# A change to a kernel

A Trainium2 kernel in Tile. Each change is traced through the code before it is run; then its result is given, and at the end why.

## The inputs

From the reference program:

~~~python
D_MODEL = 1024
BATCH = 1
SEQ = 256
DEPTH = 2
CHUNK = 64
N_A_LAYERS = max(1, DEPTH // 2)
N_B_LAYERS = DEPTH - N_A_LAYERS
GLA_HEADS = 4
GLA_DK = D_MODEL // 2 // GLA_HEADS
GLA_DV = D_MODEL // GLA_HEADS
GLA_GATE_RANK = 16
GLA_GATE_TAU = 16.0
GLA_HK = GLA_HEADS * GLA_DK
GLA_HV = GLA_HEADS * GLA_DV
GLA_IN = 2 * GLA_HK + 2 * GLA_HV + GLA_GATE_RANK
DIFF_HEADS = 8
DIFF_DH = D_MODEL // (2 * DIFF_HEADS)
DIFF_DV = 2 * DIFF_DH
DIFF_QK = DIFF_HEADS * DIFF_DH
Q_BLOCK = 128
REL_BUCKETS = 32
REL_MAX_DIST = 128
MOE_GROUPS = 4
MOE_EXPERTS_PER_GROUP = 4
MOE_EXPERTS = MOE_GROUPS * MOE_EXPERTS_PER_GROUP
MOE_TOPK = 2
MOE_FF = D_MODEL // 2
DEEPNORM_ALPHA = (2.0 * DEPTH) ** 0.25
DEEPNORM_BETA = (8.0 * DEPTH) ** -0.25
LN_EPS = 1e-5
NEG_INF = -1e30
D_CONV = 256
CONV_GROUPS = 4
CONV_WIDTH = 3
D_GMLP = 256
GMLP_HEADS = 4
GMLP_HEAD_DIM = D_GMLP // GMLP_HEADS
GMLP_CHUNK = 128
HEAD_DIM = 64
NSA_HEADS = 8
NSA_KV_HEADS = 2
NSA_GROUP = NSA_HEADS // NSA_KV_HEADS
def setup_inputs(seed=0):
    out = dict(first_inputs(seed))
    for name, value in second_inputs(seed + 1).items():
        if name != "x":
            out[name + "_2"] = value
    return out
def setup_inputs(seed=0):
    import zlib
    import numpy as np
    out = dict(_drawn_inputs(seed))
    spreads = {}
    factors = {'b_lam_k1': 8.0, 'b_lam_q2': 8.0, 'b_g_sub': 3.939, 'ck_b1_2': 2.935}
    for name, (base, spread) in spreads.items():
        noise = np.random.default_rng([zlib.crc32(name.encode()), seed]).standard_normal(out[name].shape)
        drawn = base * np.exp(spread * noise) if base else spread * noise
        out[name] = jnp.asarray(drawn.astype(out[name].dtype))
    for name, factor in factors.items():
        out[name] = (out[name] * factor).astype(out[name].dtype)
    return out
~~~

## The kernel

This version passes the check below. Parts that the changes do not touch are left out, as marked.

~~~python
import math
from contextlib import ExitStack
import concourse.bass as bass
import concourse.tile as tile
from concourse import mybir
from concourse.masks import make_identity
from concourse._compat import with_exitstack
F32 = mybir.dt.float32
F32R = mybir.dt.float32r
I32 = mybir.dt.int32
AF = mybir.ActivationFunctionType
ALU = mybir.AluOpType
AX = mybir.AxisListType.X
PSUM = bass.MemoryType.PSUM
DRAM = bass.MemoryType.DRAM
P = 128
T = 256
D = 1024
NK = D // P
# ... lines 20 to 23 left out
UNIT = 2048
# ... lines 25 to 36 left out
def block_kernel(ctx: ExitStack, tc: tile.TileContext, A: dict, out: bass.AP, stop=None, cap=CAP):
    nc = tc.nc
    V, S, G, PE = nc.vector, nc.scalar, nc.gpsimd, nc.tensor
    def pool(stack, **kw):
        return stack.enter_context(tc.tile_pool(**kw))
    def phase_pool(stack, name, bufs=1):
        return pool(stack, name=name, bufs=bufs, reuse_waits="tile")
    const = pool(ctx, name="const", bufs=1)
    stream = pool(ctx, name="stream", bufs=1)
    base = pool(ctx, name="base", bufs=1)
    tiny = pool(ctx, name="tiny", bufs=2)
    psum = pool(ctx, name="psum", bufs=2, space=PSUM)
    dram = pool(ctx, name="dram", bufs=1, space=DRAM)
    uid = [0]
    def nm(s):
        uid[0] += 1
        return f"{s}_{uid[0]}"
    def ps(tag):
        return psum.tile([P, 512], F32, tag=tag, name=nm(tag), bufs=4 if tag == "acc" else 2)
    next_unit = [0]
    behind = []
    def unit():
        u = next_unit[0]
        next_unit[0] += 1
        if u == 0:
            r = first
        else:
            r = stream.tile([P, UNIT], F32, tag="raw", name=f"raw{u}", bufs=RAW)
# ... lines 65 to 77 stand in the diff
        PE.matmul(o, ll, rh, start=False, stop=stop)
    def split(hi, lo, src):
        return [S.copy(hi, src), V.tensor_tensor(lo, src, hi, op=ALU.subtract)]
    def row_bcast(eng, dst, src, offset, n):
        eng.dma_start(dst, bass.AP(tensor=src.tensor, offset=src.offset + offset, ap=[[0, dst.shape[0]], [1, n]]))
    x32 = base.tile([P, NK, T], F32, tag="x32", name="x32_0")
    first = stream.tile([P, UNIT], F32, tag="raw", name="raw0", bufs=RAW)
    for q in range(2):
        nc.sync.dma_start(x32[:, q * 4:q * 4 + 4, :], A["xT"][:, q * 4:q * 4 + 4, :])
        nc.sync.dma_start(first[:, q * 1024:q * 1024 + 1024], A["wts"][0][:, q * 1024:q * 1024 + 1024])
    ident = const.tile([P, P], F32, name="ident")
    make_identity(nc, ident)
    io = const.tile([P, P], F32, name="io")
    G.iota(io, pattern=[[1, P]], base=1, channel_multiplier=0, allow_small_or_imprecise_dtypes=True)
    jp = const.tile([P, P], F32, name="jp")
    G.iota(jp, pattern=[[1, P]], base=0, channel_multiplier=-1, allow_small_or_imprecise_dtypes=True)
    mhalf = const.tile([P, 8], F32, name="mhalf")
    G.memset(mhalf, -0.5)
    rev = const.tile([P, 4], F32, name="rev")
    for i in range(4):
        G.memset(rev[:, i:i + 1], 4.0 - i)
    upper = const.tile([P, P], F32, name="upper")
    V.tensor_scalar(upper, jp, 0.0, None, op0=ALU.is_gt)
    ones = const.tile([P, P], F32, name="ones")
    G.memset(ones, 1.0)
    lower64 = const.tile([P, P], F32, name="lower64")
    V.tensor_scalar(lower64, jp, 0.0, None, op0=ALU.is_lt)
# ... lines 105 to 110 left out
    V.tensor_scalar(mask_ge, jp, 0.0, None, op0=ALU.is_ge)
# ... lines 112 to 115 left out
    for qb in range(2):
        G.iota(cmp_end[:, qb], pattern=[[16, 15]], base=31 - qb * P, channel_multiplier=-1,
               allow_small_or_imprecise_dtypes=True)
    cmp_neg = const.tile([P, 2, 15], F32, name="cmp_neg")
    V.tensor_scalar(cmp_neg, cmp_end, 0.0, NEG, op0=ALU.is_gt, op1=ALU.mult)
    cmp_01 = const.tile([P, 2, 15], F32, name="cmp_01")
    V.tensor_scalar(cmp_01, cmp_end, 0.0, None, op0=ALU.is_le)
    base_e = const.tile([P, 4], F32, name="base_e")
    G.memset(base_e, math.e)
    def load_router(layer):
        rw = const.tile([P, NK, 20], F32, tag="route_w", name=nm("route_w"))
        rb = const.tile([P, 20], F32, tag="route_b", name=nm("route_b"))
        tc.keep_in_program_order(S.dma_start(rw, A["route_w"][layer]))
        row_bcast(S, rb, A["route_b"], layer * 20, 20)
        return rw, rb
    def rsqrt(dst, var, n):
        t = tiny.tile([P, 4], F32, tag="rs", name=nm("rs"), bufs=4)
        V.tensor_scalar(t[:, :n], var, EPS, None, op0=ALU.add)
        G.tensor_tensor(dst, t[:, :n], mhalf[:, :n], op=ALU.pow)
    ax = base.tile([P, 2, D], F32, name="ax")
    def new_pair():
        return (base.tile([P, NK, T], F32R, tag="xh", name=nm("xh")),
                base.tile([P, NK, T], F32R, tag="xl", name=nm("xl")))
    ln_idx = [0]
    def load_gb():
        i = ln_idx[0]
        ln_idx[0] += 1
        gb = base.tile([P, 2, D], F32, tag="gb", name=nm("gb"))
        row_bcast(S, gb.rearrange("p a b -> p (a b)"), A["lnp"], i * 2 * D, 2 * D)
        return gb
# ... lines 146 to 152 stand in the diff
            r = ax[:, tb, :]
            if self.accs is not None:
                for h in range(2):
                    sl = slice(h * 512, (h + 1) * 512)
                    V.scalar_tensor_tensor(r[:, sl], self.accs[tb][h], self.scale, r[:, sl],
                                           op0=ALU.mult, op1=ALU.add)
            st = tiny.tile([P, 2, 6], F32, tag="bst", name=nm("bst"))
            mv = tiny.tile([P, 2], F32, tag="mv", name=nm("mv"))
            rs = tiny.tile([P, 1], F32, tag="rstd", name=nm("rstd"))
            for h in range(2):
                V.bn_stats(st[:, h, :], r[:, h * 512:(h + 1) * 512])
            V.bn_aggr(mv, st.rearrange("p a b -> p (a b)"))
            rsqrt(rs, mv[:, 1:2], 1)
# ... lines 166 to 172 stand in the diff
                pt = ps("acc")
                for i in range(4):
                    k = q * 4 + i
                    PE.transpose(pt[:, i * P:(i + 1) * P], r[:, k * P:(k + 1) * P], ident)
                last = put((slice(None), slice(q * 4, q * 4 + 4), slice(tb * P, tb * P + P)),
                    pt.rearrange("p (a b) -> p a b", a=4))
            return last
    def ln_to_T(ln):
        pair = new_pair()
        def step(tb):
            r = ln.rows(tb)
            with tc.high_priority():
                behind[:] = ln.transposed(tb, r, lambda sl, p: split(pair[0][sl], pair[1][sl], p))
            S.mul(r, r, ALPHA)
        return pair, step
    def check_stop(name):
        if stop == name:
            for tb in range(2):
                nc.sync.dma_start(out[0, tb * P:(tb + 1) * P, :], ax[:, tb, :])
            raise Stop()
    def mm_B(o, x, u, cb, tb=None):
        wh, wl = u
        ts_ = slice(0, T) if tb is None else slice(tb * P, tb * P + P)
        for k in range(NK):
            s = slice(k * 256 + cb * P, k * 256 + cb * P + P)
            mm3(o[:, ts_], wh[:, s], wl[:, s], x[0][:, k, ts_], x[1][:, k, ts_], k == 0, k == NK - 1)
    def mm_A(o, x, u, tb, half=None):
        wh, wl = u
        ts_ = slice(tb * P, tb * P + P)
        n = 256 if half is None else 512
        for kk in range(UNIT // n):
            k = kk + (4 * half if half else 0)
            s = slice(kk * n, kk * n + n)
            mm3(o[:, :n], x[0][:, k, ts_], x[1][:, k, ts_], wh[:, s], wl[:, s], k == 0, k == NK - 1)
    def out_proj(y, us, tb, accs):
        ts_ = slice(tb * P, tb * P + P)
        for n, (wh, wl) in enumerate(us):
            for kb in range(2):
                k = n * 2 + kb
                for h in range(2):
                    s = slice(kb * 1024 + h * 512, kb * 1024 + h * 512 + 512)
                    mm3(accs[h], y[0][:, k, ts_], y[1][:, k, ts_], wh[:, s], wl[:, s], k == 0, k == NK - 1)
    def rows_to_T(r, y, tb, k0, nk, tags):
        for q in range(0, nk, 4):
# ... lines 217 to 220 left out
            sl = (slice(None), slice(k0 + q, k0 + q + n), slice(tb * P, tb * P + P))
            split(y[0][sl], y[1][sl], pt[:, :n * P].rearrange("p (a b) -> p a b", a=n))
    def gla():
        with ExitStack() as st:
            c = phase_pool(st, "gla")
            w = phase_pool(st, "glaw", 2)
            x = new_pair()
            for q in range(4):
                sl = (slice(None), slice(q * 2, q * 2 + 2), slice(None))
                split(x[0][sl], x[1][sl], x32[sl])
# ... lines 231 to 239 left out
            pk = [ps("acc"), ps("acc")]
# ... lines 241 to 243 left out
            pl = ps("ma")
            for k in range(NK):
                PE.matmul(pl[:16, :T], wlr[:, k, :], x32[:, k, :], start=k == 0, stop=k == NK - 1)
            S.copy(lrT[0:16, :], pl[:16, :T])
            v = c.tile([P, 2, D], F32, name="v")
            def values(h):
                us = [unit(), unit()]
                po = [ps("ma"), ps("mb")]
# ... lines 252 to 258 left out
            y = c.tile([P, 2, D], F32, name="y")
            zs = y[:, 0, :].rearrange("p (a b) -> p a b", a=2)
            t = y[:, 1, :].rearrange("p (a b) -> p a b", a=2)
            for tb in range(2):
                z = ps("acc")
# ... lines 264 to 271 left out
            for tb in range(2):
                after = ps("acc")
# ... lines 274 to 277 left out
            pd = ps("acc")
# ... lines 279 to 286 left out
            for i in range(2):
                u = unit()
                for cb in range(2):
                    o = ps(("ma", "mb")[cb])
# ... lines 291 to 293 left out
            tc.keep_in_program_order(S.dma_start(ax, A["x"].rearrange("o (t p) d -> p (o t) d", p=P)))
            for tb in range(2):
                S.mul(ax[:, tb, :], ax[:, tb, :], ALPHA)
            gn = c.tile([P, D], F32, name="gn")
            row_bcast(S, gn, A["a_g_norm"], 0, D)
            gb = load_gb()
            sg = c.tile([P, 2, D], F32, name="sg")
# ... lines 301 to 303 left out
            def norm(tb):
                ss = tiny.tile([P, 4], F32, tag="ss", name=nm("ss"))
                rs = tiny.tile([P, 4], F32, tag="rs4", name=nm("rs4"))
                for h in range(4):
                    sl = slice((h % 2) * 256, (h % 2) * 256 + 256)
                    scr = w.tile([P, 256], F32, tag="scr", name=nm("scr"))
                    S.activation(scr, po[tb][h // 2][:, sl], AF.Square, scale=1.0 / 16.0, accum_out=ss[:, h:h + 1])
                rsqrt(rs, ss, 4)
                V.tensor_tensor(sg[:, tb, :], sg[:, tb, :], gn, op=ALU.mult)
                for h in range(4):
                    sl = slice((h % 2) * 256, (h % 2) * 256 + 256)
                    V.scalar_tensor_tensor(y[:, tb, h * 256:(h + 1) * 256], po[tb][h // 2][:, sl], rs[:, h:h + 1],
                                           sg[:, tb, h * 256:(h + 1) * 256], op0=ALU.mult, op1=ALU.mult)
            for ch in range(4):
                tb, half = divmod(ch, 2)
                pt = slice(half * 64, half * 64 + 64)
                if half == 0:
                    po[tb] = [ps("acc"), ps("acc")]
                cur = w.tile([P, 4, 256], F32, tag="state", name=nm("state"))
                for hp in range(2):
                    pkv = ps(("ma", "mb")[hp])
# ... lines 325 to 330 left out
                    else:
                        for i in range(2):
                            h = hp * 2 + i
                            V.scalar_tensor_tensor(cur[:, h, :], prev[:, h, :], dec[:, h, ch:ch + 1],
                                                   pkv[:, i * 256:(i + 1) * 256], op0=ALU.mult, op1=ALU.add)
                o = ps("acc")
# ... lines 337 to 340 left out
                    PE.matmul(po[tb][h // 2][pt, (h % 2) * 256:(h % 2) * 256 + 256],
                              qT[:, h, ch * 64:(ch + 1) * 64], cur[:, h, :], start=True, stop=True)
                prev = cur
                if half == 1:
                    norm(tb)
            yT = new_pair()
            us = [unit() for _ in range(4)]
            accs = []
            for tb in range(2):
                rows_to_T(y[:, tb, :], yT, tb, 0, NK, ("ma", "mb"))
                accs.append([ps("acc"), ps("acc")])
                out_proj(yT, us, tb, accs[tb])
            return LN(gb, accs), scratch, router
    def moe(layer, ln, wr, rb):
        XX = new_pair()
        xT = base.tile([P, NK, T], F32, tag="x32", name=nm("x32"))
        Xr = [[t[:, tb * 4:(tb + 1) * 4, :].rearrange("p a b -> p (a b)") for tb in range(2)] for t in XX]
        with ExitStack() as st:
            c = phase_pool(st, f"moe{layer}")
            w = phase_pool(st, f"moew{layer}", 2)
            sel_iota = io
            if cap != P:
                sel_iota = c.tile([P, P], F32, name="sel_iota")
                V.tensor_copy(sel_iota, io)
                V.memset(sel_iota[:, cap:], -1.0)
            oh = c.tile([P, 2, 4], F32, name="oh")
# ... lines 367 to 372 stand in the diff
                V.tensor_tensor(eq, eq, rev, op=ALU.mult)
                V.reduce_max(m, eq, axis=AX)
                V.tensor_scalar(eq, eq, m, None, op0=ALU.is_equal)
            routed = {}
            def route(tb):
                pl = ps("ma")
                for k in range(NK):
                    PE.matmul(pl[:, :20], xT[:, k, tb * P:(tb + 1) * P], wr[:, k, :], start=k == 0, stop=k == NK - 1)
                lg = c.tile([P, 20], F32, name=nm("lg"))
                V.tensor_tensor(lg, pl[:, :20], rb, op=ALU.add)
                gmax = c.tile([P, 1], F32, name=nm("gmax"))
                V.reduce_max(gmax, lg[:, 0:4], axis=AX)
                first_max(oh[:, tb, :], lg[:, 0:4], gmax)
                pp = ps("mb")
                for t in range(tb + 1):
                    PE.matmul(pp[:, 0:4], upper if t == tb else ones, oh[:, t, :], start=t == 0, stop=t == tb)
                V.scalar_tensor_tensor(posp[:, tb, :], pp[:, 0:4], 1.0, oh[:, tb, :], op0=ALU.add, op1=ALU.mult)
                routed[tb] = (lg, gmax)
            def slots(tb, g):
                return V.tensor_scalar(Pm[:, tb, g, :], sel_iota, posp[:, tb, g:g + 1], None, op0=ALU.is_equal)
            def weigh(tb):
                lg, gmax = routed[tb]
                def t4(s):
                    return c.tile([P, 4], F32, name=nm(s))
                def t1(s):
                    return c.tile([P, 1], F32, name=nm(s))
                o = oh[:, tb, :]
                ge, gs, es, pr, tmp = t4("ge"), t1("gs"), t4("es"), t4("pr"), c.tile([P, 4, 4], F32, name=nm("tmp"))
                V.tensor_scalar(ge, lg[:, 0:4], gmax, None, op0=ALU.subtract)
                V.tensor_tensor(tmp, lg[:, 4:20].rearrange("p (g e) -> p g e", g=4),
                                o[:, :, None].to_broadcast([P, 4, 4]), op=ALU.mult)
                V.reduce_sum(es, tmp.rearrange("p g e -> p e g"), axis=AX)
                emax, ss = t1("emax"), t1("es_s")
                V.reduce_max(emax, es, axis=AX)
                V.tensor_scalar(pr, es, emax, None, op0=ALU.subtract)
                for a, t in ((ge, gs), (pr, ss)):
                    G.tensor_tensor(a, base_e, a, op=ALU.pow)
                    V.reduce_sum(t, a, axis=AX)
                    V.reciprocal(t, t)
                V.tensor_scalar(pr, pr, ss, None, op0=ALU.mult)
                m1, m2, oh1, oh2, pr2 = t1("m1"), t1("m2"), t4("oh1"), t4("oh2"), t4("pr2")
                V.reduce_max(m1, pr, axis=AX)
                first_max(oh1, pr, m1)
                V.scalar_tensor_tensor(pr2, oh1, -2.0, pr, op0=ALU.mult, op1=ALU.add)
                V.reduce_max(m2, pr2, axis=AX)
                first_max(oh2, pr2, m2)
                V.tensor_tensor(oh1, oh1, oh2, op=ALU.add)
                V.tensor_tensor(m1, m1, m2, op=ALU.add)
                V.reciprocal(m1, m1)
                V.tensor_tensor(gs, gs, m1, op=ALU.mult)
                V.tensor_tensor(pr, pr, oh1, op=ALU.mult)
# ... lines 424 to 448 stand in the diff
                                PE.matmul(p[:, j * P:(j + 1) * P], Xr[i][tb][:, k * P:(k + 1) * P], Pg(tb),
                                          start=tb == 0, stop=tb == 1)
                        dst = res[i][:, q * 4:q * 4 + 4, :].rearrange("p a b -> p (a b)")
                        if i == 0:
                            S.copy(dst, p)
# ... lines 454 to 471 stand in the diff
                    PE.transpose(p[:, i * P:(i + 1) * P], h[:, i * P:(i + 1) * P], ident)
                return hidden_parts(p)
# ... lines 474 to 481 stand in the diff
                    ycur[0] = [ps("acc"), ps("acc")]
                for n in range(2):
                    dh, dl = unit()
                    for fb in range(2):
                        f = n * 2 + fb
                        for half in range(2):
# ... lines 488 to 495 stand in the diff
                    wh, wl = us[half] if us else unit()
                    for kk in range(4):
                        k = half * 4 + kk
                        s = slice(kk * 512, kk * 512 + 512)
                        mm3(o, xg[0][:, k, :], xg[1][:, k, :], wh[:, s], wl[:, s], k == 0, k == NK - 1)
                return o
            def prepare(g):
                Pg = lambda tb: Pm[:, tb, g, :]
                if g:
                    for tb in range(2):
                        slots(tb, g)
                return gather(Pg), Pg
            u0 = [unit(), unit()]
            for tb in range(2):
                with tc.high_priority():
                    r = ln.rows(tb)
                    act = ln.transposed(tb, r, lambda sl, p: S.copy(xT[sl], p))
                    route(tb)
                    behind[:] = [act, slots(tb, 0)]
                split(Xr[0][tb], Xr[1][tb], r)
            gb = load_gb()
            nxt = prepare(0)
            pend = None
            for e in range(16):
                g = e // 4
                if e % 4 == 0:
                    xg, Pg = nxt
                pg_ = GU(xg, "ma", None if e else u0)
                if e == 0:
# ... lines 525 to 530 stand in the diff
                if pend:
                    hT = hidden_T(pend[1])
                sgt = w.tile([P, 512], F32, tag="sg", name=nm("sg"))
                S.activation(sgt, pg_, AF.Silu)
                pu_ = GU(xg, "mb")
                h = w.tile([P, 512], F32, tag="h", name=nm("h"))
                V.scalar_tensor_tensor(h, sgt, cs[:, e % 4:e % 4 + 1], pu_, op0=ALU.mult, op1=ALU.mult)
                if pend:
                    down(pend[0], *hT, pend[2])
# ... lines 540 to 554 stand in the diff
                    Pf = c.tile([P, 2, P], F32R, tag="Pf", name=nm("Pf"))
                    io2 = w.tile([P, P], F32, tag="h", name=nm("io2"))
                    V.tensor_scalar(io2, io, float(cap), None, op0=ALU.add)
# ... lines 558 to 566 stand in the diff
                    for e in range(g * 4, g * 4 + 4):
                        gu = []
                        for which in range(2):
                            o = ps(("ma", "mb")[which])
                            src = (A["moe_w_gate"], A["moe_w_up"])[which]
                            for k in range(NK):
                                wt = c.tile([P, D], F32, tag="wt", name=nm("wt"))
                                nc.sync.dma_start(wt[:, :512], src[layer, e, k * P:(k + 1) * P, :])
                                PE.matmul(o, x32g[:, k, :], wt[:, :512], start=k == 0, stop=k == NK - 1)
                            gu.append(o)
                        sgt = w.tile([P, 512], F32, tag="sg", name=nm("sg"))
                        S.activation(sgt, gu[0], AF.Silu)
                        h = w.tile([P, 512], F32, tag="h", name=nm("h"))
                        V.scalar_tensor_tensor(h, sgt, cs[:, e % 4:e % 4 + 1], gu[1], op0=ALU.mult, op1=ALU.mult)
                        p = ps("ma")
                        for i in range(4):
                            PE.transpose(p[:, i * P:(i + 1) * P], h[:, i * P:(i + 1) * P], ident)
                        hT = w.tile([P, 4, P], F32, tag="sg", name=nm("hTf"))
                        V.tensor_copy(hT.rearrange("p a b -> p (a b)"), p)
                        for f in range(4):
                            wt = c.tile([P, D], F32, tag="wt", name=nm("wt"))
                            nc.sync.dma_start(wt, A["moe_w_down"][layer, e, f * P:(f + 1) * P, :])
# ... lines 589 to 596 stand in the diff
        tab, oneh = c[:, 0:8], c[:, 512:896]
        tabb = c[:, 1024:2048].rearrange("p (h q) -> p h q", h=8)
        tc.keep_in_program_order(S.dma_start(tab, A["rel_table"]))
        S.dma_start(oneh, A["buckets"])
        V.tensor_copy(tabb, tab[:, :, None].to_broadcast([32, 8, P]))
        for half in range(2):
            rr = base.tile([P, 4, 384], F32, tag="x32", name=nm("rr"))
            for i in range(4):
                p = ps(("ma", "mb")[i % 2])
                PE.matmul(p[:, :384], tabb[:, half * 4 + i, :], oneh, start=True, stop=True)
                S.copy(rr[:, i, :], p[:, :384])
            S.dma_start(scratch[:, half * 4:half * 4 + 4, :], rr)
        return scratch
    def diff(scratch, ln):
        x, ln_step = ln_to_T(ln)
        with ExitStack() as st:
            c = phase_pool(st, "diff")
            w = phase_pool(st, "diffw", 2)
            Tb = c.tile([P, 8, 256], F32, name="Tb")
            S.dma_start(Tb, bass.AP(tensor=scratch.tensor, offset=scratch.offset + 127,
                                    ap=[[8 * 384 - 1, P], [384, 8], [1, 256]]))
            V.memset(Tb[0:64, :, 192:256], NEG)
            lm = c.tile([P, 4, 64], F32, name="lm")
            for i, n in enumerate(("b_lam_q1", "b_lam_k1", "b_lam_q2", "b_lam_k2")):
                row_bcast(S, lm[:, i, :], A[n], 0, 64)
            lsum = c.tile([P, 2], F32, name="lsum")
# ... lines 623 to 629 left out
            V.tensor_scalar(lam, lam, LAMBDA_INIT, None, op0=ALU.add)
# ... lines 631 to 635 left out
            v = c.tile([P, 2, D], F32, name="v")
            def proj_v(h, lead=None):
                us = [unit(), unit()]
                for tb in range(2):
                    if lead:
                        lead(tb)
                    o = ps("acc")
# ... lines 643 to 646 left out
            def proj_qk(i, j, cb, u):
                o = ps("acc")
# ... lines 649 to 655 left out
            def scores(h, qb):
                blk, off = divmod(h, 2)
                hs = slice(off * 64, off * 64 + 64)
# ... lines 659 to 663 left out
                p = ps("ma")
# ... lines 665 to 667 left out
                for i in range(2):
                    V.scalar_tensor_tensor(pr[:, i, :nk], p[:, i * 256:i * 256 + nk], 0.125, bias,
                                           op0=ALU.mult, op1=ALU.add)
                V.reduce_max(mx, pr[:, :, :nk], axis=AX)
# ... lines 672 to 681 left out
            def weights_T(h, qb):
                pr = prs.pop((h, qb))
                pt = ps("mb")
# ... lines 685 to 693 left out
            def fill_v(tb):
                if tb == 0:
                    held["v"] = [unit(), unit()]
                o = ps("acc")
# ... lines 698 to 702 left out
            gb = load_gb()
# ... lines 704 to 714 left out
            accs = []
            for qb in range(2):
                pos_ = [ps("ma"), ps("mb")]
# ... lines 718 to 721 left out
                for hq in range(2):
                    ss = tiny.tile([P, 4], F32, tag="ss", name=nm("ss"))
                    rs = tiny.tile([P, 4], F32, tag="rs4", name=nm("rs4"))
# ... lines 725 to 728 left out
                    rsqrt(rs, ss, 4)
                    for i in range(4):
                        h = hq * 4 + i
                        V.scalar_tensor_tensor(y[:, qb, h * P:(h + 1) * P], pos_[hq][:, i * P:(i + 1) * P],
                                               rs[:, i:i + 1], gsub, op0=ALU.mult, op1=ALU.mult)
                rows_to_T(y[:, qb, :], yT, qb, 0, NK, ("acc",))
                accs.append([ps("acc"), ps("acc")])
                out_proj(yT, us, qb, accs[qb])
            return LN(gb, accs), router
    def ffn(ln):
        x, ln_step = ln_to_T(ln)
        with ExitStack() as st:
            w = phase_pool(st, "ffn", 2)
            nf = 2 * FF_PAIRS
            def h_pair(f):
                return (w.tile([P, T], F32R, tag="hh", name=nm("hh"), bufs=4),
                        w.tile([P, T], F32R, tag="hl", name=nm("hl"), bufs=4))
            def down(f, hT, dw, tb):
                fb = f % 2
                for h in range(2):
                    s = slice(fb * 1024 + h * 512, fb * 1024 + h * 512 + 512)
                    mm3(accs[tb][h], hT[0][:, tb * P:(tb + 1) * P], hT[1][:, tb * P:(tb + 1) * P],
                        dw[0][:, s], dw[1][:, s], f == 0, f == nf - 1)
            def rows_gu(ug, uu, tb):
                pg, pu = ps("ma"), ps("mb")
# ... lines 754 to 760 left out
            def rows_T(h, hTs, tb, tag):
                pt = ps(tag)
                ts_ = slice(tb * P, tb * P + P)
                for fb in range(2):
                    PE.transpose(pt[:, fb * P:(fb + 1) * P], h[:, fb * P:(fb + 1) * P], ident)
                for fb in range(2):
                    split(hTs[fb][0][:, ts_], hTs[fb][1][:, ts_], pt[:, fb * P:(fb + 1) * P])
            ug, uu = unit(), unit()
            hs = []
            for tb in range(2):
                ln_step(tb)
                hs.append(rows_gu(ug, uu, tb))
            gb = load_gb()
            accs = [[ps("acc") for _ in range(2)] for _ in range(2)]
            hTs = [h_pair(0), h_pair(1)]
            dw = unit()
            for tb in range(2):
                rows_T(hs[tb], hTs, tb, ("ma", "mb")[tb])
            todo = [(fb, hTs[fb], dw) for fb in range(2)]
            for pair in range(1, FF_PAIRS - 1):
                ug, uu = unit(), unit()
                dw = None
                for fb in range(2):
                    f = pair * 2 + fb
                    pg, pu = ps("ma"), ps("mb")
# ... lines 786 to 791 left out
                    hT = h_pair(f)
                    split(hT[0], hT[1], h)
                    if dw is None:
                        dw = unit()
                    todo.append((f, hT, dw))
                    while len(todo) > 1:
                        a = todo.pop(0)
                        for tb in range(2):
                            down(*a, tb)
# ... lines 801 to 804 left out
            for tb in range(2):
                h = rows_gu(ug, uu, tb)
                while todo:
                    a = todo.pop(0)
                    for t in range(2):
                        down(*a, t)
                rows_T(h, hTs, tb, ("ma", "mb")[tb])
                for fb in range(2):
                    down(f + fb, hTs[fb], dw, tb)
            return LN(gb, accs, 0.5)
    def mixer(l, ln):
        x, ln_step = ln_to_T(ln)
        with ExitStack() as st:
            c = phase_pool(st, f"mix{l}")
            w = phase_pool(st, f"mixw{l}", 2)
            w1 = []
            for i in range(2):
                w1.append(base.tile([P, 16, P], F32, tag=("x32", "gb")[i], name=nm("w1")))
# ... lines 823 to 832 left out
            split(glw[0][:, :, 0:24], glw[1][:, :, 0:24], wgl)
# ... lines 834 to 845 left out
            for tb in range(2):
                ln_step(tb)
                o = ps("ma")
                mm_A(o, x, uv, tb)
                S.copy(vv[:, tb, :], o[:, :256])
                o = ps("mb")
# ... lines 852 to 856 left out
            for i in range(2):
                o = ps(("ma", "mb")[i])
# ... lines 859 to 867 left out
                kxs.append(kx)
# ... lines 869 to 871 left out
            for i in range(2):
                o = ps("acc")
                mm_B(o, x, uu, i)
                S.activation(uT[:, i, :], o[:, :T], AF.Gelu_apprx_tanh)
                p = ps("acc")
# ... lines 877 to 879 left out
                V.tensor_tensor(b1, p[:, 30:31], pcol[:, 32 + i:33 + i], op=ALU.add)
                hci = c.tile([P, 30], F32, name=f"hc{i}")
                S.activation(hci, p[:, :30], AF.Gelu_apprx_tanh, bias=b1)
                hc.append(hci)
            gt = c.tile([P, 2, 8, 3], F32, name="gt")
            p = ps("acc")
# ... lines 886 to 889 left out
            p = ps("acc")
            for tb in range(2):
                PE.transpose(p[:, tb * 32:(tb + 1) * 32], gT[:, tb * P:(tb + 1) * P], ident[0:32, 0:32])
            V.tensor_scalar(gt.rearrange("p t h b -> p t (h b)"),
                            p[:, :64].rearrange("p (t e) -> p t e", t=2)[:, :, 0:24], 0.5, 0.5,
                            op0=ALU.mult, op1=ALU.add)
            for tb in range(2):
                bst = tiny.tile([P, 6], F32, tag="bst1", name=nm("bst1"))
                mv = tiny.tile([P, 2], F32, tag="mv", name=nm("mv"))
                rs = tiny.tile([P, 1], F32, tag="rstd", name=nm("rstd"))
                V.bn_stats(bst, vg[:, tb, :])
                V.bn_aggr(mv, bst)
                rsqrt(rs, mv[:, 1:2], 1)
                V.scalar_tensor_tensor(vg[:, tb, :], vg[:, tb, :], mv[:, 0:1], gmb[:, 0, :],
                                       op0=ALU.subtract, op1=ALU.mult)
                V.scalar_tensor_tensor(vg[:, tb, :], vg[:, tb, :], rs, gmb[:, 1, :], op0=ALU.mult, op1=ALU.add)
            kT = c.tile([P, 2, T], F32, name="kT")
            u = unit()
            for cb in range(2):
                o = ps("acc")
# ... lines 910 to 912 left out
            p = ps("ma")
# ... lines 914 to 918 left out
            p = ps("mb")
# ... lines 920 to 926 left out
            for i in range(2):
                u = unit()
                for cb in range(2):
                    o = ps("acc")
# ... lines 931 to 935 left out
            def fill_conv(i, cb):
                if cb == 0:
                    held["u"] = unit()
                o = ps("acc")
# ... lines 940 to 942 left out
            def fill_gmlp():
                for hp in range(2):
                    p = ps("acc")
# ... lines 946 to 950 left out
                    V.tensor_tensor(yb[:, hp, :].rearrange("p (c q) -> p c q", c=2),
                                    p[:, :T].rearrange("p (c q) -> p c q", c=2),
                                    bsb[:, hp, None, :].to_broadcast([P, 2, P]), op=ALU.add)
# ... lines 954 to 957 left out
            def cmp_scores(qb):
# ... lines 959 to 961 left out
                for g in range(2):
                    pc = ps("ma")
                    for r in range(4):
                        PE.matmul(pc[:, r * 15:r * 15 + 15], qT[g * 64:(g + 1) * 64, r, qb * P:(qb + 1) * P],
                                  kcT[g * 64:(g + 1) * 64, :], start=True, stop=True)
                    V.scalar_tensor_tensor(sc[:, g * 4:g * 4 + 4, :],
                                           pc[:, :60].rearrange("p (a b) -> p a b", a=4), 0.125,
                                           cmp_neg[:, qb, None, :].to_broadcast([P, 4, 15]),
                                           op0=ALU.mult, op1=ALU.add)
                m8 = tiny.tile([P, 8], F32, tag="m8", name=nm("m8"))
                V.reduce_max(m8, sc, axis=AX)
# ... lines 973 to 975 left out
                V.reduce_sum(s8, sc, axis=AX)
# ... lines 977 to 981 left out
            def cmp_T(cp):
                pt = ps("mb")
# ... lines 984 to 993 left out
            def scores(n):
# ... lines 995 to 1001 left out
                p = ps("ma")
# ... lines 1003 to 1005 left out
                V.scalar_tensor_tensor(pr3, p.rearrange("p (a b) -> p a b", a=per), 0.125,
                                       mask_causal[:, None, 256 - nk:].to_broadcast([P, per, nk]),
                                       op0=ALU.mult, op1=ALU.add)
                V.reduce_max(mx[:, :per], pr3, axis=AX)
# ... lines 1010 to 1017 left out
            def weights_T(n):
                pr = prs.pop(n)
                pt = ps("mb")
# ... lines 1021 to 1026 left out
            def values(n):
# ... lines 1028 to 1030 left out
                if qb not in oacc:
                    oacc[qb] = ps("acc")
# ... lines 1033 to 1042 left out
            orow = base.tile([P, 2, 512], F32, tag="x32", name=nm("orow"))
            gb = load_gb()
            mix = {}
            def rows_out(qb):
                S.copy(orow[:, qb, :], oacc[qb])
                rows_to_T(orow[:, qb, :], mix["yT"], qb, 4, 4, ("mb",))
            def convolve():
# ... lines 1050 to 1052 left out
                for cb in range(2):
                    cw = lambda i: pcol[:, 34 + cb * 3 + i:35 + cb * 3 + i]
                    V.tensor_scalar(ya[:, cb, :], ha[:, cb, :], cw(2), None, op0=ALU.mult)
                    V.scalar_tensor_tensor(ya[:, cb, 1:], ha[:, cb, :T - 1], cw(1), ya[:, cb, 1:],
                                           op0=ALU.mult, op1=ALU.add)
                    V.scalar_tensor_tensor(ya[:, cb, 2:], ha[:, cb, :T - 2], cw(0), ya[:, cb, 2:],
                                           op0=ALU.mult, op1=ALU.add)
                V.tensor_tensor(ya, ya, ba, op=ALU.mult)
                yT = mix["yT"] = new_pair()
                split(yT[0][:, 0:2, :], yT[1][:, 0:2, :], ya)
                split(yT[0][:, 2:4, :], yT[1][:, 2:4, :], yb)
            cps = [cmp_scores(0)]
            NS = len(steps)
            for n in range(NS + 3):
                if n < NS:
                    scores(n)
                if n == 2:
                    cps.append(cmp_scores(1))
                if fills:
                    fills.pop(0)()
                if n in (1, 4):
                    cTs.append(cmp_T(cps[len(cTs)]))
# ... lines 1075 to 1078 left out
                if n == 7:
# ... lines 1080 to 1082 left out
                    accs = [[ps("acc"), ps("acc")]]
                    out_proj(mix["yT"], us, 0, accs[0])
            rows_out(1)
            accs.append([ps("acc"), ps("acc")])
            out_proj(mix["yT"], us, 1, accs[1])
            return LN(gb, accs)
# ... lines 1089 to 1112 left out
        for tb in range(2):
# ... lines 1114 to 1117 left out
def _layout(inputs):
    import numpy as np
    g = {k: np.asarray(v) for k, v in inputs.items()}
    def cols(w):
        n = w.shape[1] // 256
        return w.reshape(8, P, n, 256).transpose(2, 1, 0, 3).reshape(n, P, UNIT)
    def halves(w):
        n = w.shape[1] // 512
        return w.reshape(2, 4, P, n, 512).transpose(3, 0, 2, 1, 4).reshape(2 * n, P, UNIT)
    def rows(w):
        n = w.shape[0] // 256
        return w.reshape(n, 2, P, 1024).transpose(0, 2, 1, 3).reshape(n, P, UNIT)
# ... lines 1130 to 1133 left out
    def moe(l):
# ... lines 1135 to 1137 left out
        for e in range(16):
            units.extend([gw[e], uw[e]])
            if e:
                units.append(dw[e - 1])
        units.append(dw[15])
# ... lines 1143 to 1146 left out
    units.append(wv[0:2])
    for j in range(2):
        for p_ in parts:
            units.append(p_[j:j + 1])
    units += [wv[2:4], rows(g["b_w_out"][0])]
    moe(1)
    def ffn(n, l):
        gw, uw = cols(g[f"ffn{n}_gate_2"][l]), cols(g[f"ffn{n}_up_2"][l])
        dw = rows(g[f"ffn{n}_down_2"][l])
        units.append(np.stack([gw, uw, dw], 1).reshape(-1, P, UNIT))
    for l in range(2):
# ... lines 1158 to 1160 left out
        for s in (np.concatenate([w[:, 2176:2304], w[:, 2432:2560]], 1), w[:, 1024:1280],
# ... lines 1162 to 1164 left out
            units.append(cols(s))
        units.append(rows(g["w_out_2"][l]))
        ffn(2, l)
    flat = np.empty((N_UNITS, P, UNIT), np.float32)
    at = 0
# ... lines 1170 to 1215 left out
def kernel(**inputs):
# ... lines 1217 to 1223 left out
    out = nc.dram_tensor("out_0_dram", (1, T, D), F32, kind="ExternalOutput").ap()
# ... lines 1225 to 1228 left out
~~~

## The check

Each version is built for the chip and then run in the instruction-level simulator with its race detector on. The run must end, and the outputs must be finite and agree with the reference within bounds. A version can fail by a data race, a semaphore race, a deadlock, NaN or inf, wrong values, a read of memory that it has not written, or a refusal by the build. The simulator fills memory that was never written with NaN and refuses most reads of bytes that still belong to an earlier tile. Tile gives a tile its slot at its first write; tiles of one tag take their slots in the order in which the code first writes them, while other ready work may be reordered; a deadlock over slots is found when the kernel is built.

## Change 1, to the kernel above

~~~diff
--- before.py
+++ after.py
@@ -65,13 +65,17 @@
             nc.sync.dma_start(r, A["wts"][u])
         hi = stream.tile([P, UNIT], F32R, tag="hi", name=f"hi{u}", bufs=HL)
         lo = stream.tile([P, UNIT], F32R, tag="lo", name=f"lo{u}", bufs=HL)
-        with ExitStack() as st:
-            for ins in behind:
-                st.enter_context(tc.issue_after(ins.ins))
-            for c in range(2):
-                s = slice(c * UNIT // 2, (c + 1) * UNIT // 2)
-                split(hi[:, s], lo[:, s], r[:, s])
+        for c in range(2):
+            s = slice(c * UNIT // 2, (c + 1) * UNIT // 2)
+            for ins in split(hi[:, s], lo[:, s], r[:, s]):
+                queue_behind(ins)
         return hi, lo
+    def queue_behind(ins):
+        for b in behind:
+            if b.ins.engine == ins.ins.engine:
+                tc.add_manual_dep(ins.ins, b.ins.name,
+                                  mybir.DependencyInfo(mybir.DependencyClass.NoSync, mybir.DependencyReason.DATA),
+                                  reason="issue order")
     def mm3(o, lh, ll, rh, rl, start, stop):
         PE.matmul(o, lh, rh, start=start, stop=False)
         PE.matmul(o, lh, rl, start=False, stop=False)
@@ -146,7 +150,13 @@
     class LN:
         def __init__(self, gb, accs=None, scale=1.0):
             self.gb, self.accs, self.scale = gb, accs, scale
+            self.last = None
         def rows(self, tb):
+            if tb:
+                with tc.issue_after(self.last.ins):
+                    return self._high(tb)
+            return self._high(tb)
+        def _high(self, tb):
             with tc.high_priority():
                 return self._rows(tb)
         def _rows(self, tb):
@@ -166,7 +176,8 @@
             for h in range(2):
                 sl = slice(h * 512, (h + 1) * 512)
                 V.scalar_tensor_tensor(r[:, sl], r[:, sl], mv[:, 0:1], self.gb[:, 0, sl], op0=ALU.subtract, op1=ALU.mult)
-                V.scalar_tensor_tensor(r[:, sl], r[:, sl], rs, self.gb[:, 1, sl], op0=ALU.mult, op1=ALU.add)
+                self.last = V.scalar_tensor_tensor(r[:, sl], r[:, sl], rs, self.gb[:, 1, sl],
+                                                   op0=ALU.mult, op1=ALU.add)
             return r
         def transposed(self, tb, r, put):
             for q in range(2):
@@ -367,6 +378,8 @@
             posp = c.tile([P, 2, 4], F32, name="posp")
             Pm = c.tile([P, 2, 4, P], F32R, name="Pm")
             comb = c.tile([P, 2, 4, 4], F32, name="comb")
+            cnt = c.tile([P, 1], F32, name="cnt")
+            cnti = c.tile([P, 1], I32, name="cnti")
             def first_max(eq, val, mx):
                 m = tiny.tile([P, 1], F32, tag="fm", name=nm("fm"))
                 V.tensor_scalar(eq, val, mx, None, op0=ALU.is_equal)
@@ -424,25 +437,25 @@
                 V.tensor_scalar(pr, pr, gs, None, op0=ALU.mult)
                 V.tensor_tensor(comb[:, tb], o[:, :, None].to_broadcast([P, 4, 4]),
                                 pr[:, None, :].to_broadcast([P, 4, 4]), op=ALU.mult)
-            def group_weights(Pg, g, tag):
-                p = ps("acc")
+            def group_weights(Pg, g, tag, bank="acc"):
+                p = ps(bank)
                 for tb in range(2):
                     PE.matmul(p[:, 0:4], Pg(tb).bitcast(F32), comb[:, tb, g, :], start=tb == 0, stop=tb == 1)
                 cs = w.tile([P, 4], F32, tag="cs" + tag, name=nm("cs"))
                 V.tensor_copy(cs, p[:, 0:4])
                 return cs
-            def group_PT(Pg, tag):
-                p = ps("acc")
+            def group_PT(Pg, tag, bank="acc"):
+                p = ps(bank)
                 for tb in range(2):
                     PE.transpose(p[:, tb * P:(tb + 1) * P], Pg(tb).bitcast(F32), ident)
                 PT = w.tile([P, T], F32R, tag="PT" + tag, name=nm("PT"))
                 S.copy(PT, p[:, :T])
                 return PT
-            def gather(Pg):
+            def gather(Pg, banks=("acc", "acc")):
                 res = [w.tile([P, NK, P], F32R, tag=f"xg{i}", name=nm("xg")) for i in range(2)]
                 for q in range(2):
                     for i in range(2):
-                        p = ps("acc")
+                        p = ps(banks[i])
                         for j in range(4):
                             k = q * 4 + j
                             for tb in range(2):
@@ -454,18 +467,24 @@
                         else:
                             V.tensor_copy(dst, p)
                 return res
-            def scatter(PT, yacc):
+            def scatter(PT, yacc, banks=("acc", "acc")):
                 yhl = base.tile([P, 2, D], F32R, tag="x32", name=nm("yhl"))
                 yh, yl = yhl[:, 0, :], yhl[:, 1, :]
                 for h in range(2):
                     split(yh[:, h * 512:(h + 1) * 512], yl[:, h * 512:(h + 1) * 512], yacc[h])
+                res = []
+                for tb in range(2):
+                    res.append([ps(banks[h]) for h in range(2)])
+                    for h in range(2):
+                        sl = slice(h * 512, (h + 1) * 512)
+                        PE.matmul(res[tb][h], PT[:, tb * P:(tb + 1) * P], yh[:, sl], start=True, stop=False)
+                        PE.matmul(res[tb][h], PT[:, tb * P:(tb + 1) * P], yl[:, sl], start=False, stop=True)
+                return res
+            def add(res):
                 for tb in range(2):
                     for h in range(2):
-                        p = ps("acc")
                         sl = slice(h * 512, (h + 1) * 512)
-                        PE.matmul(p, PT[:, tb * P:(tb + 1) * P], yh[:, sl], start=True, stop=False)
-                        PE.matmul(p, PT[:, tb * P:(tb + 1) * P], yl[:, sl], start=False, stop=True)
-                        V.tensor_tensor(ax[:, tb, sl], ax[:, tb, sl], p, op=ALU.add)
+                        V.tensor_tensor(ax[:, tb, sl], ax[:, tb, sl], res[tb][h], op=ALU.add)
             def hidden_T(h):
                 p = ps("acc")
                 for i in range(4):
@@ -474,8 +493,9 @@
             def hidden_parts(p):
                 hh = w.tile([P, 4, P], F32R, tag="hh", name=nm("hh"))
                 hl = w.tile([P, 4, P], F32R, tag="hl", name=nm("hl"))
-                split(hh.rearrange("p a b -> p (a b)"), hl.rearrange("p a b -> p (a b)"), p)
+                hidden_last[:] = split(hh.rearrange("p a b -> p (a b)"), hl.rearrange("p a b -> p (a b)"), p)
                 return hh, hl
+            hidden_last = []
             ycur = [None]
             def down(e, hh, hl, PT):
                 if e % 4 == 0:
@@ -488,8 +508,8 @@
                             s = slice(fb * 1024 + half * 512, fb * 1024 + half * 512 + 512)
                             mm3(ycur[0][half], hh[:, f, :], hl[:, f, :], dh[:, s], dl[:, s],
                                 e % 4 == 0 and f == 0, e % 4 == 3 and f == 3)
-                if e % 4 == 3:
-                    scatter(PT, ycur[0])
+                if e % 4 == 3 and PT is not None:
+                    add(scatter(PT, ycur[0]))
             def GU(xg, tag, us=None):
                 o = ps(tag)
                 for half in range(2):
@@ -525,6 +545,11 @@
                     for tb in range(2):
                         weigh(tb)
                         S.mul(ax[:, tb, :], ax[:, tb, :], ALPHA)
+                    pc = ps("acc")
+                    for tb in range(2):
+                        PE.matmul(pc[:, 0:4], ones, oh[:, tb, :], start=tb == 0, stop=tb == 1)
+                    V.reduce_max(cnt, pc[:, 0:4], axis=AX)
+                    V.tensor_copy(cnti, cnt)
                 if e % 4 == 0:
                     cs = group_weights(Pg, g, "")
                     PT = group_PT(Pg, "")
@@ -540,15 +565,9 @@
                 if e % 4 == 3 and g < 3:
                     nxt = prepare(g + 1)
                 pend = (e, h, PT)
-            down(15, *hidden_T(pend[1]), pend[2])
-            behind.clear()
-            pc = ps("ma")
-            for tb in range(2):
-                PE.matmul(pc[:, 0:4], ones, oh[:, tb, :], start=tb == 0, stop=tb == 1)
-            cnt = c.tile([P, 1], F32, name="cnt")
-            V.reduce_max(cnt, pc[:, 0:4], axis=AX)
-            cnti = c.tile([P, 1], I32, name="cnti")
-            V.tensor_copy(cnti, cnt)
+            hT = hidden_T(pend[1])
+            down(15, *hT, None)
+            behind[:] = hidden_last
             n_max = nc.values_load(cnti[0:1, 0:1], min_val=0, max_val=T)
             with tc.If(n_max > cap):
                 for g in range(4):
@@ -558,9 +577,9 @@
                     for tb in range(2):
                         V.tensor_scalar(Pf[:, tb, :], io2, posp[:, tb, g:g + 1], None, op0=ALU.is_equal)
                     Pg = lambda tb: Pf[:, tb, :]
-                    xg = gather(Pg)
-                    cs = group_weights(Pg, g, "f")
-                    PT = group_PT(Pg, "f")
+                    xg = gather(Pg, ("ma", "mb"))
+                    cs = group_weights(Pg, g, "f", "ma")
+                    PT = group_PT(Pg, "f", "mb")
                     x32g = c.tile([P, NK, P], F32, tag="x32g", name=nm("x32g"))
                     V.tensor_tensor(x32g, xg[0].bitcast(F32), xg[1].bitcast(F32), op=ALU.add)
                     yacc = [ps("acc"), ps("acc")]
@@ -589,8 +608,9 @@
                             for half in range(2):
                                 PE.matmul(yacc[half], hT[:, f, :], wt[:, half * 512:(half + 1) * 512],
                                           start=e % 4 == 0 and f == 0, stop=e % 4 == 3 and f == 3)
-                    scatter(PT, yacc)
-        return LN(gb)
+                    add(scatter(PT, yacc, ("ma", "mb")))
+            accs = scatter(pend[2], ycur[0])
+        return LN(gb, accs)
     def rel_bias():
         scratch = dram.tile([P, 8, 384], F32, name="bias_dram")
         c = base.tile([32, 2048], F32, tag="gb", name="relb")
~~~

### Trace

1. The diff, hunk by hunk.
 - `unit`: `issue_after` around the weight splits becomes `queue_behind`, a NoSync edge per split on the engine of each entry of `behind`.
 - `LN`: new `self.last`; `rows(1)` is traced under `issue_after(self.last.ins)`.
 - `moe` head: `cnt`, `cnti` allocated earlier in pool `c`, same shapes.
 - `group_weights`, `group_PT`, `gather`: PSUM tag becomes an argument.
 - `scatter`: four PSUM tiles are filled and returned; `add` performs the `ax` sums.
 - `hidden_parts` records its split in `hidden_last`; `down` skips the scatter if `PT is None`.
 - e == 0: the count matmul (`pc`, tag "acc"), `cnt` and `cnti` move here.
 - Tail: `down(15, *hT, None)`, `behind[:] = hidden_last`, the fallback uses "ma"/"mb", then `accs = scatter(pend[2], ycur[0])` and `LN(gb, accs)`.

2. `queue_behind`. It calls `add_manual_dep(ins.ins, b.ins.name, DependencyInfo(NoSync, DATA), reason=...)`, the argument form of the framework's own description. Could the edge run backwards and form a cycle? `ins` is traced at the time of the call and `b` was traced before, so all edges run from newer to older, as `issue_after` edges did. `split` returns `[S.copy, V.tensor_tensor]`; `behind` holds one ScalarE and one VectorE instruction, in moe as `[act, slots(tb, 0)]`. The engine test selects one each. `queue_behind` is defined in the enclosing function before any `unit()` call executes. No cycle arises.

3. `LN.rows`. For tb=0 `self.last` is None and the branch is skipped; `_rows(0)` leaves the second-half `scalar_tensor_tensor` in it. For tb=1 the argument is evaluated before `_rows(1)` overwrites it. Only VectorE instructions of rows(1) gain an edge, to an older VectorE instruction. The tiny tiles `bst`, `mv`, `rstd` have two slots each and are filled tb 0 then tb 1, so the edge agrees with slot order. It could only break if some caller ran `rows(1)` first. The printed callers, `ln_to_T` and moe, loop tb upwards; the final caller near line 1114 is left out, though its loop header is `for tb in range(2)`.

4. The early count. `oh[:, 0]` and `oh[:, 1]` are written by `first_max` in `route(0)` and `route(1)`, both traced before the e loop. `pc[:, 0:4]` is a two-step sum, start at tb=0, stop at tb=1. `reduce_max` reads one PSUM tensor into `cnt`, and `tensor_copy` casts to int32 in SBUF, both legal on VectorE. Later readers: `values_load(cnti[0:1, 0:1])`, still inside pool `c`. All four "acc" slots are available here: the incoming `accs` were read in rows(0) and rows(1), and the gather tiles are freed by their copies.

5. PSUM totals: "acc" 4 banks, "ma" 2, "mb" 2, eight in all. Does the wider `scatter` deadlock in the main loop? Take e=4, `down(3)`: `ycur` holds 2 acc. Before it, `group_weights`, `group_PT` and `hidden_T` each take one and free it on copy. In `scatter` the splits are the last readers of `ycur`; `res[0]` takes the 2 remaining banks, and `res[1]` takes the two freed after the splits. The splits depend only on `ycur` and `yhl`, not on `res[1]`. Then `add` frees all four, and `down(4)` takes the next `ycur`. At e=8 and e=12 the same holds. During `prepare(g+1)` at e=3, 7, 11 `ycur` holds 2 and the gather rotates through the other 2, as before.

6. The fallback with `ycur` alive. `ycur[0]` holds 2 acc through the If. Each group takes `yacc`, 2 acc, so 4. Any third acc use inside would block forever: `gather` uses `("ma", "mb")`, `group_weights` "ma", `group_PT` "mb", the gate and up tiles "ma"/"mb", the transposes "ma", and `scatter` `("ma", "mb")` twice, exactly 2 + 2 slots. `hidden_T`, which takes "acc", is not called there. Group g+1 gets `yacc` once the splits of group g are done. GU's last "ma" and "mb" tiles were read by the Silu and the multiply. No shortage follows, taken or not.

7. Among what must survive the If: `ycur[0]` (last write closed with stop at e=15, f=3), `pend[2]` and `ident`. `PT` has tag "PT", while the fallback writes "PTf", so no rotation replaces it. `yhl` has tag "x32", one slot: each fallback `yhl` is released by its matmuls before the next first write, and the final one is last. Both its halves are written by `split` before the reads. `PT` is F32R and `yh` F32R, a matched pair. The call stands inside the `with`, so `w` is still open.

8. Arithmetic. Before, group 3 was added to `ax` by `scatter`. Now rows computes `accs[tb][h] * 1.0 + r`, with `r = ax[:, tb]` already multiplied by ALPHA and holding groups 0 to 2 plus fallback terms. `res[tb][h]` matches the index `accs[tb][h]`. One PSUM operand and one SBUF operand is legal on VectorE; the Trainium skill's PSUM page bars only two PSUM tensor inputs. The sum is unchanged apart from rounding order.

9. Four acc banks now leave moe. Does the next phase need "acc" before rows(0)? In `ffn`, units come first, then `ln_step(0)`: rows(0) reads `accs[0]` and frees 2 banks, `transposed` uses 2, and `rows_gu` uses "ma"/"mb"; its own four accs come after both steps. In `diff`, `proj_v` calls `lead(tb)` before `o = ps("acc")`. The lambda computation between has left-out lines, as do the call sites. `gla` hands four acc banks to moe the same way, so the shape of the handover is already exercised; no printed line contradicts it.

10. `behind[:] = hidden_last` crosses the If. The next `unit()` splits then point at a split before the If, on the same engine. Those instructions are earlier in every program order, and data edges such as `ycur` cross it as well. No unit is taken inside the If. A NoSync edge carries no semaphore, so no data protection depends on it; `hi`/`lo`/`raw` keep their tracked dependencies. Whether the builder resolves such a name across an If is not printed.

11. Weighing. Slots, values, written bytes and operands all close. The riskiest new access is holding `ycur` over the fallback, closed by `gather(Pg, ("ma", "mb"))` and its companions, which leave the other two acc banks to `yacc`. The residual doubts are the manual edge over the If and unseen "acc" uses in `diff`. The forecast is a pass.

Verdict before the run: it passes the check (chance of passing: 81 in 100).

### Result

The version deadlocked.

~~~text
DeadlockException: Deadlock detected!
Tile gb_833_5609 (needed by I-5610, InstDMACopy from kernel.py::86) is waiting for a slot of tag 'gb' of pool 'base' (bufs=1); all of that tag's slots are held by gb_101_1087.
Tile acc_319_3687 (needed by I-3627, BassTileConditionalBlock from kernel.py::572) is waiting for a slot of tag 'acc' of pool 'psum' (bufs=4); only 2 of that tag's slots are held (by acc_287_3252, acc_288_3253), but this control-flow block can't start until as many are free as its body uses.
Tile raw119_5723 (needed by I-5724, InstDMACopy from kernel.py::65) is waiting for a slot of tag 'raw' of pool 'stream' (bufs=5); all of that tag's slots are held by raw114_5369, raw115_5429, raw116_5489, raw117_5549, raw118_5631.
If the tiles on a line above must be live at the same time, raise bufs= for their tag or give some of them another tag.
  line 1245, in kernel: with tile.TileContext(nc, schedule_with_timeline_sim=True) as tc:
~~~

## Trying a fix

The fault is in the second line of the message: the block of `tc.If(n_max > cap)` needs `acc_319_3687`, 2 of 4 "acc" slots are held by `acc_287_3252` and `acc_288_3253`, and the block must find as many free as its body uses. Counted back through the `nm` calls, 319 is the first `yacc` tile of group 0, and 287 and 288 are `ycur[0]`, made in `down(12)`. `down(15, *hT, None)` leaves them unread until `accs = scatter(pend[2], ycur[0])` behind the block. The body fills eight `yacc` tiles over four groups, so its use evidently exceeds the two that step 6 allowed. The "gb" and "raw" waits follow from this one. A repair can keep "acc" out of the body: "ma" and "mb" are idle there, and the late scatter stays.

~~~diff
--- before.py
+++ after.py
@@ -583,5 +583,5 @@
                     x32g = c.tile([P, NK, P], F32, tag="x32g", name=nm("x32g"))
                     V.tensor_tensor(x32g, xg[0].bitcast(F32), xg[1].bitcast(F32), op=ALU.add)
-                    yacc = [ps("acc"), ps("acc")]
+                    yacc = [ps("ma"), ps("mb")]
                     for e in range(g * 4, g * 4 + 4):
                         gu = []
~~~

The body then asks for no "acc" slot, so `ycur[0]` can stay. In "ma" and "mb" `yacc` holds one slot each; gate, up and transpose tiles rotate through the other. In `scatter`, `res[0]` takes the free pair and `res[1]` the pair that the splits release, so two slots per tag suffice, and `add` frees them for the next group. Left open are the manual edges over the block and unseen "acc" uses in `diff`, which the deadlock may have hidden. Chance of passing: 83 in 100.

The patched version passed the check.

The run confirms that "acc" slots blocked the block: with `yacc` in "ma" and "mb" the version builds and passes; it was not run on a chip. The patch cures the fault for the check and keeps the late scatter. The try called "ma" and "mb" idle in the body, which is wrong: the gather, weight, transpose, gate, up and scatter tiles use them there. What helps is that no tile kept across the block holds one of their slots, and that beside `yacc` one slot per tag is enough for the gate, up and transpose tiles. Whether the check took that branch is not shown.

## Why change 1 failed

The Tile `If` here starts only when as many "acc" slots are free as its body uses, as the message says, and a tile whose last read has to come behind the block cannot give its slot up before it. Before the change, `down(15, *hidden_T(pend[1]), pend[2])` scattered in front of the `If`, so `ycur[0]` had been read and its slots could be free when the block began.

On a chip. The build stops while the instructions are being ordered, so no program exists and nothing reaches a chip.

The trace in hindsight. Step 6 went wrong: "Each group takes `yacc`, 2 acc, so 4", then "No shortage follows, taken or not". It counted tiles live at one moment. Step 7 listed `ycur[0]` as surviving the `If` without asking what the block needs free at its start. Step 11 named this very place and closed it with `gather(Pg, ("ma", "mb"))`, which removes the gather tiles but leaves eight `yacc` allocations over four groups.

Tile's description says an `If` schedules everything inside as a discrete unit, which should have prompted a count for the whole body. The exact claim, slots free before the start, comes from the message. The number that the builder counted is not printed; it is more than two. The patched version takes "acc" out of the body altogether, so it does not narrow that number. Step 10's doubt about the manual edge is not what the message reports, and the patched version passes with those edges in place.

To carry over. When a change keeps a tile alive across a Tile `If`, count the slots of its tag that remain free before the block against what the whole body may use under that tag, up to all of the tag's slots, and not against the peak of live tiles read off one group in code order. Check also whether the held tile's release comes only after the block.
